# A change to a kernel

A Trainium2 kernel in raw Bass. Each change is traced through the code before it is run; then its result is given, and at the end why.

## The inputs

From the reference program:

~~~python
D_MODEL = 1024
BATCH = 1
SEQ = 512
DEPTH = 1
NSA_HEADS = 8
NSA_KV_GROUPS = 2
NSA_HPG = NSA_HEADS // NSA_KV_GROUPS
NSA_HEAD_DIM = 64
CMP_BLOCK = 32
CMP_STRIDE = 16
CMP_HIDDEN = 256
SLC_BLOCK = 64
SLC_COUNT = 16
WINDOW = 512
Q_BLOCK = 128
ROPE_THETA = 500000.0
ROPE_DIM = NSA_HEAD_DIM // 4
RET_HEADS = 4
RET_HEAD_DIM = 128
RET_CHUNK = 128
RET_ROT_BASE = 10000.0
MLP_HIDDEN = 4 * D_MODEL
NORM_EPS = 1e-6
NEG = -1e30
BIG = 1e30
NSA_Q_W = NSA_HEADS * NSA_HEAD_DIM
NSA_KV_W = NSA_KV_GROUPS * NSA_HEAD_DIM
RET_W = RET_HEADS * RET_HEAD_DIM
IN_SIZES = (NSA_Q_W, NSA_KV_W, NSA_KV_W, NSA_KV_W, NSA_KV_W, NSA_KV_W, NSA_KV_W, 3 * NSA_HEADS,
            RET_W, RET_W, RET_W, RET_W, D_MODEL, D_MODEL)
IN_WIDTH = sum(IN_SIZES)
CHUNK = 64
HEAD_DIM = 64
FOX_HEADS = 8
DSA_HEADS = 8
IDX_HEADS = 8
IDX_DIM = 32
TOPK_MAX = 256
ROPE_FRACTION = 4
D_FF = 2816
N_SUBLAYERS = 3
FOX_WIDTH = FOX_HEADS * HEAD_DIM
DSA_WIDTH = DSA_HEADS * HEAD_DIM
D_IN = sum(IN_SIZES_2)
def setup_inputs(seed=0):
    out = dict(first_inputs(seed))
    for name, value in second_inputs(seed + 1).items():
        if name != "x":
            out[name + "_2"] = value
    return out
def setup_inputs(seed=0):
    import zlib
    import numpy as np
    out = dict(_drawn_inputs(seed))
    spreads = {}
    factors = {'norm_mix': 3.777,
     'cmp_pos_k': 8.0,
     'cmp_pos_v': 3.876,
     'norm_mlp': 3.072,
     'norm_final': 2.802,
     'ada_b_2': 3.493,
     'norm_g_2': 4.241,
     'fox_f_bias_2': 64.0,
     'fox_qk_g_2': 8.0,
     'dsa_qk_g_2': 8.0}
    for name, (base, spread) in spreads.items():
        noise = np.random.default_rng([zlib.crc32(name.encode()), seed]).standard_normal(out[name].shape)
        drawn = base * np.exp(spread * noise) if base else spread * noise
        out[name] = jnp.asarray(drawn.astype(out[name].dtype))
    for name, factor in factors.items():
        out[name] = (out[name] * factor).astype(out[name].dtype)
    return out
~~~

## The kernel

This version passes the check below. Parts that the changes do not touch are left out, as marked.

~~~python
import math
from contextlib import ExitStack
import numpy as np
import concourse.bass as bass
from concourse import mybir
F32 = mybir.dt.float32
F32R = mybir.dt.float32r
I32 = mybir.dt.int32
ALU = mybir.AluOpType
ACT = mybir.ActivationFunctionType
AX = mybir.AxisListType.X
P = 128
S = 512
# ... lines 14 to 40 left out
def weight_stream():
    at, n = {}, 0
    for name, count in (("nsa", 10), ("rq", 4), ("cmpk", 4), ("rk", 4), ("cmpv", 4), ("rvg", 8), ("mixb1", 12), ("mixa1", 12), ("out1", 8),
# ... lines 44 to 47 left out
        at[name] = n
        n += count
    return at, n
AT, N_SLABS = weight_stream()
def proj_blocks():
    rope = lambda t, i, trig, perm, scale=1.0: ("rope", t, i, trig, perm, scale)
    nsa = [("B", W1["q"] + 128 * b, 256, True, [rope("qT", 2 * b + c, 0, C_PN, 0.125) for c in range(2)]) for b in range(2)]
# ... lines 55 to 72 left out
def plan_projection(blocks):
    chunks, per_block = [], []
    for n, b in enumerate(blocks):
        mine = []
        if b[0] in "BT":
            for c in b[4]:
                if c[0] in ("rope", "norm", "normrope"):
                    mine.append(len(chunks))
                    chunks.append(c)
        per_block.append(mine)
    turns = []
    for n in range(len(blocks) + 2):
# ... lines 85 to 89 left out
        if not any(kind == "ms" for kind, _ in now):
            now.sort(key=lambda turn: chunks[turn[1]][0] == "normrope")
        turns.append(now)
    return chunks, turns
def mix_kernel(nc, T, out):
    with ExitStack() as ctx:
# ... lines 96 to 99 left out
        def sb(name, shape, dt=F32, at=None):
            size = int(np.prod(shape[1:])) * 4
            if at is None:
                at = used[0]
                used[0] += (size + 31) // 32 * 32
                assert used[0] <= 229344, used[0]
            return nc.alloc_sbuf_tensor_at(name, list(shape), dt, offset=at)
# ... lines 107 to 118 left out
        t4 = lambda name, at, n=4, dt=F32: sb(name, [P, n, S], dt, R + at * KB)
        rqT, rkT, qT, srg, kvT, rv = (t4(n, a) for n, a in (("rqT", 0), ("rkT", 8), ("qT", 16), ("srg", 24),
# ... lines 121 to 193 left out
        P3 = [st, tmp, trig[:, :, :, :].rearrange("p a b n -> p (a b) n")]
# ... lines 195 to 197 left out
        BUF = dict(rqT=rqT, rkT=rkT, qT=qT, srg=srg, kvT=kvT, rv=rv, vrow=vrow, fqT=fqT, fkT=fkT, dqT=dqT, fv=fv,
                   iqT=iqT, ikT=ikT, dkT=dkT)
        ps = ctx.enter_context(nc.psum_tensor("ps", [P, 8, S], F32))
# ... lines 201 to 256 left out
        PEND = dict(zip(BL, [*list(P0.values())[1:], p]))
        GEND = dict(zip(BL, [*list(G0.values())[1:], g]))
        post_event, last_event = {}, {}
        for name in BL:
            p = P0[name]
            for turn in PLAN[name][1]:
                for kind, v in turn:
# ... lines 264 to 268 left out
        for name in BL:
            for v in range(len(PLAN[name][0])):
                SLOT_FREE[name, v] = slot_event.get(v % 4, -1) + 1
# ... lines 272 to 274 left out
        for name in BL:
            for turn in PLAN[name][1]:
                for kind, v in turn:
# ... lines 278 to 282 left out
        N_ROPE, ROPE_SLOT, ROPE_BANK, ROPE_OUT, SLOT_TURNED = {}, {}, {}, {}, {}
        turned = {}
        for name in TWO_PASS:
            v, g = 0, G0[name]
            for b in BL[name]:
                for c, chunk in enumerate(b[4] if b[0] == "B" else ()):
                    if chunk[0] == "rope":
                        if v >= TWO_PASS[name]:
                            continue
                        N_ROPE[name, v], ROPE_SLOT[name, v], ROPE_BANK[name, v] = len(N_ROPE), c, (g + c) % 4
                        SLOT_TURNED[name, v] = turned.get(c, 0)
# ... lines 294 to 300 left out
        for name, blocks in BL.items():
            g, s = G0[name], AT[name]
            for b in blocks:
                s += {"A": 2, "B": 2, "K": 1, "W": 4}.get(b[0], 0)
                for x in range(n_out[b[0]]):
                    if x == {"A": 3, "B": 1, "K": 0, "W": 3}.get(b[0]):
# ... lines 307 to 314 left out
        TAIL = dict(out1=2, down1=3, f1down1=2, out2=2)
        X_BEFORE_DOWN = dict(out1=8, down0=16, down1=24, f1down0=40, f1down1=48, out2=56, f2down0=64, f2down1=72)
        H_NORM = {0: 0, 1: 1, 3: 2, 4: 3, 5: 4}
        GAIN = {0: vec[:, V_MIX:V_MIX + 8], 1: vec[:, V_MLP:V_MLP + 8], 3: gfin, 4: geff[:, 8:16], 5: geff[:, 16:24]}
        SHIFT = {3: mod[:, 0:8], 4: mod[:, 24:32], 5: mod[:, 48:56]}
        QKG = {0: V2_FQ, 1: V2_FK, 2: V2_DQ, 3: V2_DK}
        DOWN_K = dict(down0=16, down1=16, f1down0=12, f1down1=10, f2down0=12, f2down1=10, out1=8, out2=8)
        for d, name in enumerate(X_BEFORE_DOWN):
            for m in range(KD):
                DOWN_DONE[name, m] = (dn_done, 7 * d + m + 1) if m < KD - 1 else (w_used, AT[name] + DOWN_K[name])
        def one_done(done, name, n, c, slab):
            return (done, n + (5 if name[-1] == "2" else 1)) if c == 0 else (w_used, AT[name] + 3 * n + slab)
        UNITS1 = [(i, cc, b) for i in range(NT) for cc in range(2) for b in range(3)]
# ... lines 328 to 333 stand in the diff
        TURNS2 = [sum(BLOCKS2[:u]) for u in range(len(UNITS2) + 1)]
        FILL2 = [0, 2, 4, 4, 4, 4, 6, 8, 10, 12, 14, 16, 17, 19, 20, 21, 22, 23, 24]
        N_SELECT = 2 + 2 * (TOPK // 8)
        SELECTED = [0, 0, 4, 12, 20, 28, 38, 48, 58, 67, 76, 83, 89, 95, 102, 102, 102, 102, 102]
        at_qk, at_max, at_exp, at_nrm, at_tr, at_pt, at_pv, at_hi, at_done = (
            {ph: sem(f"{ph}_{w}") for ph in ("nsa", "fd")} for w in ("qk", "max", "exp", "nrm", "tr", "pt", "pv", "hi", "done"))
        mb_g, mb_p, mb_sig, mb_m = (sem(n) for n in ("mb_g", "mb_p", "mb_sig", "mb_m"))
        ma_g, ma_p, ma_sig, ma_m, ma_t, ma_hi = (sem(n) for n in ("ma_g", "ma_p", "ma_sig", "ma_m", "ma_t", "ma_hi"))
        masks_ready = sem("masks_ready")
        fd_rcp, fd_scaled = sem("fd_rcp"), sem("fd_scaled")
        BLOCK_ORDER = {"mixb1": (0, 1, 2, 3), "mixa2": (0, 3, 2, 1)}
        BRANCH = {"mixb1": [(0, 0), (0, 1), (1, 0), (1, 1), (0, 2), (1, 2), (2, 0), (2, 1), (2, 2), (3, 0), (3, 1), (3, 2)],
                  "mixa2": [(n, q) for n in BLOCK_ORDER["mixa2"] for q in (0, 1)] + [(n, 2) for n in BLOCK_ORDER["mixa2"]]}
# ... lines 347 to 363 left out
        for i, hs in UNITS:
            SUMS.append(SUMS[-1] + len(hs))
# ... lines 366 to 372 left out
        def _(sp):
            def load_vectors():
                vectors = [(V_MIX, T["norm_mix"][0]), (V_MLP, T["norm_mlp"][0]), (V_FINAL, T["norm_final"]),
                           (V_G2, T["norm_g_2"][0].rearrange("s d -> (s d)")), (V_C, T["c_2"][0]), (V_ADAB, T["ada_b_2"][0])]
                for at, v in vectors:
                    n = v.shape[0] // P
                    sp.dma_start(rows[at:at + n, 0:P], v.rearrange("(r p) -> r p", p=P)).then_inc(ld_rows, 16)
                for at, v in ((V2_PEK, T["cmp_pos_k"][0]), (V2_PEV, T["cmp_pos_v"][0])):
                    sp.dma_start(rows[at:at + CMP_S, P:2 * P], v.rearrange("(s l) d -> s (l d)", l=2)).then_inc(ld_rows, 16)
                for at, v in ((V2_FQ, T["fox_qk_g_2"][0]), (V2_DQ, T["dsa_qk_g_2"][0])):
                    for half in range(2):
                        sp.dma_start(rows[at:at + 2, P + 64 * half:P + 64 * half + 64], v).then_inc(ld_rows, 16)
# ... lines 385 to 391 left out
            def load(s, src, after=None):
# ... lines 393 to 401 left out
                if len(src.shape) == 4:
                    for g in range(2):
                        dst = raw[:, slot, :].rearrange("p (k g n) -> p k g n", k=src.shape[1], g=2)[:, :, g, :]
                        sp.dma_start(dst, src[:, :, g, :]).then_inc(w_landed[slot], 16)
                    return
                for a in (0, 64):
                    dst = raw[a:a + 64, slot, :]
                    if len(src.shape) == 3:
                        dst = dst.rearrange("p (k n) -> p k n", k=src.shape[1])
# ... lines 411 to 449 left out
            def load_up(name, c0, ws):
                s0 = AT[name]
                per = 2 * len(ws)
                n = {"up0": 4, "up1": 4}.get(name, (6 if name.endswith("0") else 5))
# ... lines 454 to 520 left out
        def _(pool):
# ... lines 522 to 545 left out
            def fd_attention():
                for r in range(1, len(UNITS2) + 3):
                    if r - 1 < len(UNITS2):
                        u = r - 1
                        pool.wait_ge(fd_rcp, u + 1)
                        for h in range(2):
                            w = P3[u % 3][:, h, 0:BLOCKS2[u] * P]
# ... lines 553 to 565 left out
        def _(pe):
# ... lines 567 to 604 left out
            def token_sums(src, bank, first, last):
                for t in range(NT):
                    mm = pe.matmul(ps[:, bank, t:t + 1], src[:, t * P:t * P + P], cst[:, C_MEAN:C_MEAN + 1],
                                   start=first and t == 0, stop=last, skip_group_check=True)
                return mm
            def spread(n, bank):
                for t in range(NT):
                    mm = pe.matmul(ps[:, bank, t * P:t * P + P], root[:, n, t:t + 1].broadcast_to([P, P]), ident,
# ... lines 613 to 624 left out
            def projection(name, hn):
# ... lines 626 to 630 left out
                def bank(x):
# ... lines 632 to 638 left out
                def post_products(n):
                    nonlocal p
                    for kind, v in turns[n]:
# ... lines 642 to 649 left out
                        else:
# ... lines 651 to 657 left out
                            if (name, v) in N_ROPE:
                                pe.wait_ge(rope_lo, N_ROPE[name, v] + 1)
                                turn, half = permr[:, perm - C_PN:perm - C_PN + P], ROPE_SLOT[name, v]
                                pe.matmul(ps[:, 4 + p % 4, :], turn, ropehi[:, half, :], start=True, stop=False)
                                pe.matmul(ps[:, 4 + p % 4, :], turn, ropelo[:, half, :], start=False, stop=True)\
                                  .then_inc(pj_post, 1)
                                p += 1
                                continue
# ... lines 666 to 668 left out
                for n in range(len(blocks) + 2):
                    if n < len(blocks):
                        b = blocks[n]
                        if b[0] == "B":
                            banks = [bank(g)]
                            for q in range(2):
                                pe.wait_ge(w_split, s + 1)
                                hi, lo = slab(s)
                                for x in range(8):
# ... lines 678 to 681 left out
                                    if c == len(banks):
                                        banks.append(bank(g + 1))
                                    cc = slice(P * c, P * c + P)
                                    mm = three(ps[:, banks[c], :], hi[:, k, cc], lo[:, k, cc], hhi[:, kk, :], hlo[:, kk, :],
# ... lines 686 to 690 left out
                            for c in range(2):
                                if b[4][c][0] in ("rope", "norm", "normrope"):
                                    out_of.append(g + c)
                            g += 2
                        elif b[0] == "A":
                            banks = []
                            for q in range(2):
                                pe.wait_ge(w_split, s + 1)
                                hi, lo = slab(s)
                                for t in range(NT):
                                    if q == 0:
                                        banks.append(bank(g + t))
# ... lines 703 to 712 left out
                        elif b[0] == "W":
                            banks = []
                            for q in range(4):
                                pe.wait_ge(w_split, s + 1)
                                hi, lo = slab(s, 2)
                                for t in range(NT):
                                    if q == 0:
                                        banks.append(bank(g + t))
# ... lines 721 to 734 left out
                            continue
                        elif b[0] == "G":
                            pe.wait_ge(wsm_ready, 1)
                            w, bk = b[1], bank(g)
# ... lines 739 to 747 left out
                            bk = bank(g + 1)
# ... lines 749 to 753 left out
                            continue
                        elif b[0] == "N":
                            pe.wait_ge(wsm_ready, 2)
                            w, bk = b[1], bank(g)
# ... lines 758 to 762 left out
                        elif b[0] == "R":
                            pe.wait_ge(pj_ev, GEND["fox"])
                            w, bk = b[1], bank(g)
# ... lines 766 to 770 left out
                        elif b[0] == "T":
                            pe.wait_ge(pj_ev, g - 1)
                            pe.matmul(ps[:, bank(g), :], cst[:, C_DUP:C_DUP + P], dkv, start=True, stop=True).then_inc(pj_mm, 1)
                            for x, src in ((1, ikrow), (2, dkv)):
                                bk = bank(g + x)
                                for t in range(NT):
                                    rows_ = src[:, t, :] if x == 1 else src[:, t * P:t * P + P]
                                    mm = pe.transpose(ps[:, bk, t * P:t * P + P], rows_, ident)
# ... lines 779 to 781 left out
                        else:
                            pe.wait_ge(w_split, s + 1)
                            hi, lo = slab(s, KD)
                            bk = bank(g)
# ... lines 786 to 791 left out
            def head_sum(h):
                pe.wait_ge(rt_ev, h + 1)
                for t in range(NT):
                    mm = pe.matmul(ps[:, 5, NT * h + t:NT * h + t + 1], SQ[h][:, t * P:t * P + P],
                                   cst[:, C_HD128:C_HD128 + 1], start=True, stop=True)
                mm.then_inc(rt_sum, 1)
            def root_spread(h):
                pe.wait_ge(rt_rcp, h + 1)
                for t in range(NT):
                    mm = pe.matmul(ps[:, 3 + h % 2, t * P:t * P + P], root[:, h, t:t + 1].broadcast_to([P, P]), ident,
                                   start=True, stop=True)
                mm.then_inc(rt_spread, 1)
            def retention():
# ... lines 805 to 813 left out
                for x in range(16 + 2):
# ... lines 815 to 822 left out
                    if x % NT == 2 and 6 <= x:
                        head_sum(x // NT - 1)
                    if x % NT == 0 and 8 <= x:
                        root_spread(x // NT - 2)
# ... lines 827 to 839 left out
            def compress_out():
# ... lines 841 to 843 left out
                for kv in range(2):
                    for hc in range(2):
                        at = (2 * kv + hc) * 64
                        mm = pe.transpose(ps[:, 7, at:at + 62], hidrow[0:62, kv, P * hc:P * hc + P], cst[0:62, C_ID:C_ID + 62])
# ... lines 848 to 899 left out
                        pe.wait_ge(mb_sig, before + 2 * n + c + 1)
                    if name == "mixb1" and (n, step) == (0, 2):
                        pe.wait_ge(*outs_ready)
                hi, lo = slab(s)
                rhi, rlo = (hhi, hlo) if step < 2 else outs
                for k in range(k0, k1):
                    kk = 4 * step + k if step < 2 else k
                    mm = three(ps[:, branch_bank(name, n, c, step), :], hi[:, k, P * c:P * c + P], lo[:, k, P * c:P * c + P],
                               rhi[:, kk, :], rlo[:, kk, :], kk == 0, kk == (7 if step < 2 else 3))
                if k1 == 4 and k1 > k0:
                    if c == 1:
                        mm.then_inc(w_used, 1)
                    elif step > 0:
                        mm.then_inc((mb_g, mb_p)[step - 1], 1)
# ... lines 914 to 926 stand in the diff
                    if j == 0:
                        pe.wait_ge(at_nrm["nsa"], u + 1)
                        if u == 0:
                            pe.wait_ge(rt_m, 4)
                    if t >= 2:
                        pe.wait_ge(at_pt["nsa"], t - 1)
                    for p in range(2):
                        for g in range(2):
                            mm = pe.transpose(ps[0:nk, 3 + t % 2, (2 * g + p) * P:(2 * g + p + 1) * P],
                                              P3[u % 3][:, 2 * p + g, j * P:j * P + nk], ident)
                    mm.then_inc(at_tr["nsa"], 1)
                def values(u, j):
                    i, cc, b = UNITS1[u]
                    t, nk = TURNS1[u] + j, min(P, WIDTH1[u])
                    if u % 6 == 0 and u > 0:
                        pe.wait_ge(at_done["nsa"], u // 6)
                    pe.wait_ge(at_pt["nsa"], t + 1)
                    for g in range(2):
                        v = vcmp[0:N_CMP, 64 * g:64 * g + 64] if b == 0 else \
                            vrow[:, j, 128 * (b - 1) + 64 * g:128 * (b - 1) + 64 * g + 64]
                        mm = pe.matmul(ps[64 * g:64 * g + 64, 5, 256 * cc:256 * cc + 256], v,
                                       SQ[t % 4][0:nk, 256 * g:256 * g + 256], start=b == 0,
                                       stop=b == 2 and j == BLOCKS1[u] - 1)
                    mm.then_inc(at_pv["nsa"], 1)
                def branch_b(d, k0, k1):
                    branch("mixb1", d, k0, k1, O1["b"], (rt_done, 4))
# ... lines 953 to 958 stand in the diff
                            head_sum(3)
                    half = (nb + 1) // 2
                    for part, blocks in enumerate((range(half), range(half, nb))):
                        if part == 1 and r < n:
                            score_pair(r, 1)
                            if r == 0:
                                root_spread(3)
                        for j in blocks:
                            turn(r - 2, j)
                        if r < n:
                            branch_b(r, 2 * part, 2 * part + 2)
                        for j in blocks:
                            values(r - 2, j)
            def mix_last(name, outs, outs_ready):
# ... lines 973 to 1004 left out
            def fd_attention():
                def score_pair(u, p):
                    kind, i, cc = UNITS2[u]
                    n, c, x = (i + 1) * P, 2 * cc + p, 4 * u + 2 * p
                    if x >= 2:
                        pe.wait_ge(at_exp["fd"], x - 1)
                    for g in range(2):
                        rows_ = slice(64 * g, 64 * g + 64)
                        q, k = (fqT, fkT[rows_, c, 0:n]) if kind == "fox" else (dqT, dkT[rows_, 0, 0:n])
                        mm = pe.matmul(ps[:, (x + g) % 3, 0:n], q[rows_, c, i * P:(i + 1) * P], k, start=True,
                                       stop=kind == "dsa")
                        if kind == "dsa":
                            mm.then_inc(at_qk["fd"], 1)
                    if kind == "dsa":
                        return
                    for g in range(2):
                        h, rows_ = 2 * c + g, slice(64 * g, 64 * g + 64)
                        if x == 0:
                            pe.wait_ge(f_ready, g + 1)
                        pe.matmul(ps[:, (x + g) % 3, 0:n], selr[rows_, h:h + 1].broadcast_to([64, P]), FThl[rows_, 0:n],
                                  start=False, stop=True).then_inc(at_qk["fd"], 1)
                def turn(u, j):
                    t = TURNS2[u] + j
                    if j == 0:
                        pe.wait_ge(at_nrm["fd"], u + 1)
                        pe.wait_ge(fd_scaled, u + 1)
                    if t >= 2:
                        pe.wait_ge(at_pt["fd"], t - 1)
                    else:
                        pe.wait_ge(mb_sig, 8 + t + 1)
                    for p in range(2):
                        for g in range(2):
                            mm = pe.transpose(ps[:, 3 + t % 2, (2 * g + p) * P:(2 * g + p + 1) * P],
                                              P3[u % 3][:, 2 * p + g, j * P:j * P + P], ident)
                    mm.then_inc(at_tr["fd"], 1)
                def values(u, j):
                    kind, i, cc = UNITS2[u]
                    t = TURNS2[u] + j
                    if u % 2 == 0 and u > 0 and j == 0:
                        pe.wait_ge(at_done["fd"], u // 2)
                    pe.wait_ge(at_pt["fd"], t + 1)
                    if kind == "fox":
                        for p in range(2):
                            for g in range(2):
                                c = 2 * cc + p
                                v = fv[:, j, 64 * (2 * c + g):64 * (2 * c + g) + 64]
                                mm = pe.matmul(ps[64 * g:64 * g + 64, 5, P * c:P * c + P], v,
                                               SQ[t % 4][:, P * (2 * g + p):P * (2 * g + p) + P], start=j == 0 and p == 0,
                                               stop=j == i, skip_group_check=True)
                    else:
                        for g in range(2):
                            mm = pe.matmul(ps[64 * g:64 * g + 64, 5, 256 * cc:256 * cc + 256], dvrow[:, j, :],
                                           SQ[t % 4][:, 256 * g:256 * g + 256], start=j == 0, stop=j == i)
                    mm.then_inc(at_pv["fd"], 1)
# ... lines 1059 to 1062 left out
                for r in range(n + 2):
                    nb = BLOCKS2[r - 2] if r >= 2 else 0
# ... lines 1065 to 1069 left out
                    if r < n:
                        score_pair(r, 0)
                    half = (nb + 1) // 2
                    for part, blocks in enumerate((range(half), range(half, nb))):
                        if part == 1:
                            if 2 * r + 1 < len(UNITS):
                                index_unit(2 * r + 1)
                            if r < n:
                                score_pair(r, 1)
                        for j in blocks:
                            turn(r - 2, j)
                        filler(r, quarters * part // 2, quarters * (part + 1) // 2)
                        for j in blocks:
                            values(r - 2, j)
            def down(name, ahi, alo, ready, ready0, banks_free):
# ... lines 1085 to 1102 left out
                tail = TAIL.get(name, 1)
# ... lines 1104 to 1127 left out
            def up(h):
# ... lines 1129 to 1154 left out
                turn = lambda b: lambda: turn_modulation(b)
                turns = ({3: {1: lambda: (turn_modulation(0), late_sum(0)), 3: lambda: late_spread(0)}},
                         {0: {3: turn(1)}, 1: {3: turn(2)}, 3: {1: turn(3)}})[h]
                for i in range(4):
                    blocks(i, i == 0, turns.get(i, {}))
            def ffn_up(f, h, hn):
# ... lines 1161 to 1188 left out
                if f == 0 and h == 0:
                    turn = lambda b: lambda: turn_modulation(b)
                    turns = {0: {3: turn(4)}, 1: {3: turn(5)}, 3: {0: lambda: (late_sum(1), turn_modulation(6))},
                             4: {3: turn(7)}, 5: {0: lambda: late_spread(1), 3: turn(8)}}
                    for i in range(n):
                        blocks(i, i == 0, turns.get(i, {}))
# ... lines 1195 to 1267 left out
        def _(sc):
# ... lines 1269 to 1292 left out
            def norm(n, late=()):
                if n == 0:
# ... lines 1295 to 1303 left out
                    sc.activation(root[:, 0, :], early[:, 1:1 + NT], ACT.Sqrt, bias=col(C_EPS), scale=1.0 / D).then_inc(n_root, 1)
# ... lines 1305 to 1308 left out
                else:
                    e = STAT[n]
                    sc.activation(early[:, n + 2:n + 3], col(C_EPS), ACT.Sqrt)
                    for m in range(KD):
                        sc.wait_ge(x_ready, X_BEFORE_NORM[n] + m + 1)
                        sc.activation(SQUARES[m], xT[:, m, :], ACT.Square, scale=gtil[:, m:m + 1] if n == 3 else 1.0)\
# ... lines 1315 to 1330 left out
            def plain_highs(n, late):
                for m in range(KD):
                    sc.wait_ge(x_ready, X_BEFORE_NORM[n] + m + 1)
                    sc.activation(hhi[:, m, :], xT[:, m, :], ACT.Identity, scale=GAIN[n][:, m:m + 1]).then_inc(n_hi, 1)
# ... lines 1335 to 1339 left out
            def projection(name, hooks={}):
# ... lines 1341 to 1344 left out
                for n in range(len(BL[name]) + 2):
                    if n in hooks:
                        hooks[n]()
                    if n < len(BL[name]):
# ... lines 1349 to 1375 left out
                        for c in (b[4] if b[0] in "BT" else ()):
# ... lines 1377 to 1386 left out
                            else:
                                if SLOT_FREE[name, v]:
                                    sc.wait_ge(pj_dve, SLOT_FREE[name, v])
                                scale = c[5] if c[0] == "rope" else 1.0
                                a = sc.activation(st[:, v % 4, :], o, ACT.Copy, scale=scale)
# ... lines 1392 to 1396 left out
                                if (name, v) in N_ROPE:
                                    if SLOT_TURNED[name, v]:
                                        sc.wait_ge(pj_post, SLOT_TURNED[name, v])
                                    sc.activation(ropehi[:, ROPE_SLOT[name, v], :], o, ACT.Copy, scale=scale)\
# ... lines 1401 to 1429 left out
                    if n < len(BL[name]):
                        for _ in range({"A": 2, "B": 2, "K": 1, "W": 2}.get(BL[name][n][0], 0)):
# ... lines 1432 to 1437 left out
                for h in range(4):
                    sc.wait_ge(rt_pv, 4 * h + 4)
                    sc.activation(SQ[h], ps[:, 3 + h % 2, :], ACT.Square).then_inc(rt_ev, 1)
                    sc.activation(rkT[:, h, :], ps[:, 3 + h % 2, :], ACT.Copy)
                    sc.wait_ge(rt_sum, h + 1)
                    sc.activation(root[:, h, :], ps[:, 5, NT * h:NT * h + NT], ACT.Sqrt, bias=col(C_EPS)).then_inc(rt_root, 1)
                retention_high(0)
            def shift_dmas(kv):
                for g in range(2):
                    src = kvT[64 * g:64 * g + 64, kv, :]
                    sc.dma_start(kshift[0:64, g, :], src).then_inc(cm_shift, 16)
                    sc.dma_start(kshift[64:128, g, 0:S - 1], src[:, 1:S]).then_inc(cm_shift, 16)
            def nsa_attention():
                def exponentials(u, p):
                    for g in range(2):
                        h = 2 * p + g
                        x = 4 * u + h
# ... lines 1455 to 1461 stand in the diff
                    sc.wait_ge(at_tr["nsa"], t + 1)
                    if t >= 4:
                        sc.wait_ge(at_pv["nsa"], t - 3)
                    sc.activation(SQ[t % 4][0:nk, :], ps[0:nk, 3 + t % 2, :], ACT.Copy).then_inc(at_pt["nsa"], 1)
                def outputs(i):
                    sc.wait_ge(at_pv["nsa"], TURNS1[6 * i + 6])
                    sc.activation(O1["a"][0][:, :, i * P:(i + 1) * P], ps[:, 5, :].rearrange("p (c n) -> p c n", c=4),
                                  ACT.Copy).then_inc(at_hi["nsa"], 1)
                n = len(UNITS1)
                for r in range(n + 2):
                    if r >= 8 and r % 6 == 2:
                        outputs(r // 6 - 1)
                    nb = BLOCKS1[r - 2] if r >= 2 else 0
                    half = (nb + 1) // 2
                    for part, blocks in enumerate((range(half), range(half, nb))):
# ... lines 1477 to 1480 left out
                    for h in {0: (1,), 1: (2,), 2: (3,)}.get(r, ()):
                        retention_high(h)
                    if r < n:
# ... lines 1484 to 1486 left out
                        if step == 1:
# ... lines 1488 to 1490 left out
                            sc.activation(branch_gate("mixb1", m, c), ps[:, 6 + c, :], ACT.Tanh, scale=0.5).then_inc(mb_sig, 1)
# ... lines 1492 to 1505 left out
            def fd_attention():
                def exponentials(u, p):
                    n = BLOCKS2[u] * P
                    for g in range(2):
                        h = 2 * p + g
                        x = 4 * u + h
                        sc.wait_ge(at_max["fd"], x + 1)
                        if u >= 3 and h == 0:
                            sc.wait_ge(at_tr["fd"], TURNS2[u - 2])
                        sc.activation(P3[u % 3][:, h, 0:n], ps[:, x % 3, 0:n], ACT.Exp, scale=-1.0,
                                      bias=nmax[:, u % 4, h:h + 1], accum_out=ssum[:, u % 4, h:h + 1]).then_inc(at_exp["fd"], 1)
                def normalise(u):
                    sc.wait_ge(fd_rcp, u + 1)
                    for h in range(2, 4):
                        w = P3[u % 3][:, h, 0:BLOCKS2[u] * P]
                        a = sc.activation(w, w, ACT.Copy, scale=rcpg[:, u % 4, h:h + 1])
# ... lines 1522 to 1533 left out
                def index_relu(u):
# ... lines 1535 to 1539 left out
                    sc.activation(rel[u % 2][:, :, 0:w], ps[:, 6:8, 0:w], ACT.Relu, scale=32 ** -0.5).then_inc(ix_relu, 1)
                def filled(units):
                    for d in units:
# ... lines 1543 to 1545 left out
                        if step == 1:
                            sc.wait_ge(*branch_done(mb_g, "mixa2", n, c, 1))
                            sc.activation(branch_gate("mixa2", n, c), ps[:, branch_bank("mixa2", n, c, 1), :], ACT.Tanh,
                                          scale=0.5).then_inc(mb_sig, 1)
                n = len(UNITS2)
                for r in range(n + 2):
                    nb = BLOCKS2[r - 2] if r >= 2 else 0
# ... lines 1553 to 1557 left out
                    half = (nb + 1) // 2
                    for part, blocks in enumerate((range(half), range(half, nb))):
# ... lines 1560 to 1569 left out
            def forget():
# ... lines 1571 to 1574 left out
                sc.activation(e, e, ACT.Exp, scale=-1.0).then_inc(f_l, 1)
# ... lines 1576 to 1608 left out
            def ffn_up(f, h):
                u0 = 22 * f + 12 * h
                def chunks(i, units=(0, 0)):
                    at = lambda c, k: i * 2 + (u0 + c + k)
# ... lines 1613 to 1622 left out
                    for c in range(2):
                        sc.wait_ge(ff_m2, at(c, 1))
# ... lines 1625 to 1647 left out
            def small_weights(count, parts):
                for lo, src in parts:
                    sc.dma_start(wsm[:, :, lo:lo + src.shape[2]], src).then_inc(ld_wsm, 16)
# ... lines 1651 to 1737 left out
        def _(v_):
# ... lines 1739 to 1931 left out
                link(ve.tensor_copy(blkhi[:, :, :], blkf))
                ve.tensor_tensor(blklo[:, :, :], blkf, blkhi[:, :, :].bitcast(F32), ALU.subtract).then_inc(cm_blk, 1)
            def compress_hidden(kv):
                ve.wait_ge(cm_sig, kv + 1)
                ve.tensor_tensor(hidrow[0:62, kv, :], ps[0:62, 0, 0:256], hidrow[0:62, kv, :], ALU.mult).then_inc(cm_hid, 1)
            def compress_out():
                ve.wait_ge(cm_turn, 1)
                ve.tensor_copy(hidc[:, :, :, :].rearrange("p v c n -> p (v c n)").rearrange("p (a n) -> p a n", a=4)[:, :, 0:62],
                               ps[:, 7, 0:256].rearrange("p (a n) -> p a n", a=4)[:, :, 0:62]).then_inc(cm_hidT, 1)
                ve.memset(kcmpT[:, N_CMP:32], 0.0).then_inc(cm_done, 1)
                ve.wait_ge(cm_out, 1)
                ve.tensor_copy(kcmpT[:, 0:N_CMP], ps[:, 7, 0:N_CMP]).then_inc(cm_done, 1)
                ve.tensor_copy(vcmp[0:N_CMP, :], ps[0:N_CMP, 7, P:2 * P]).then_inc(cm_done, 1)
            def nsa_attention():
# ... lines 1946 to 1956 stand in the diff
                def normalise(u):
                    i, cc, b = UNITS1[u]
                    q = rcpg[:, u % 4, :]
                    gate = gates[:, i, :].rearrange("p (g c b) -> p c g b", g=2, c=4)[:, 2 * cc:2 * cc + 2, :, b]
                    ve.wait_ge(at_exp["nsa"], 4 * u + 4)
                    link(ve.reciprocal(q, ssum[:, u % 4, :]))
                    q22 = q.rearrange("p (c g) -> p c g", c=2)
                    link(ve.tensor_tensor(q22, q22, gate, ALU.mult))
                    for h in range(4):
                        w = P3[u % 3][:, h, 0:WIDTH1[u]]
                        ins = ve.tensor_scalar(w, w, q[:, h:h + 1], None, ALU.mult)
                    ins.then_inc(at_nrm["nsa"], 1)
                def outputs(i):
                    ve.wait_ge(at_hi["nsa"], i + 1)
# ... lines 1971 to 1973 left out
                def branch_b(d):
                    (n, step), c = BRANCH["mixb1"][d // 2], d % 2
                    if step < 2:
                        return
                    ve.wait_ge(*branch_done(mb_p, "mixb1", n, c, 2))
                    ve.wait_ge(mb_sig, 2 * n + c + 1)
                    ve.scalar_tensor_tensor(out=partb[:, 2 * n + c, :], in0=branch_gate("mixb1", n, c), scalar=1.0, in1=ps[:, 6 + c, :],
                                            op0=ALU.add, op1=ALU.mult).then_inc(mb_m, 1)
                ve.wait_ge(masks_ready, 1)
                ve.wait_ge(pj_ev, GEND["nsa"])
                first = gates[:, 0, :].rearrange("p (h b) -> p h b", b=3)[:, :, 0]
                link(ve.tensor_scalar(first, first, col(C_AV), None, ALU.mult))
                n = len(UNITS1)
                for r in range(n + 2):
                    if r >= 8 and r % 6 == 2:
                        outputs(r // 6 - 1)
                    if r < n:
                        maxima(r, 0)
                        if r == 0:
                            retention_root(3)
                    if 1 <= r <= n:
                        normalise(r - 1)
                    if r < n:
                        maxima(r, 1)
                        if r == 0:
                            retention_scale(3)
                        branch_b(r)
                outputs(3)
            def mix_last(name, part, hi, lo):
                b8 = 8 if name[-1] == "2" else 0
                for n in range(4):
                    if n >= 1:
                        ve.wait_ge(mx_ready, b8 + 2 * n)
                    for c in range(2):
                        ve.wait_ge(ma_sig, b8 + 2 * n + c + 1)
                        ve.wait_ge(*one_done(ma_p, name, n, c, 3))
                        ve.tensor_tensor(tmp[:, c, :], ps[:, c, :], st[:, c, :], ALU.mult).then_inc(ma_m, 1)
                    for c in range(2):
                        ve.wait_ge(ma_m, b8 + 2 * n + c + 1)
                        ve.scalar_tensor_tensor(out=tmp[:, c, :], in0=part[2 * n + c], scalar=0.5, in1=tmp[:, c, :],
# ... lines 2014 to 2018 left out
            def fd_attention():
                def maxima(u, p):
                    for g in range(2):
                        h = 2 * p + g
                        ve.wait_ge(at_qk["fd"], 4 * u + h + 1)
                        if u >= 4 and h == 0:
                            ve.wait_ge(at_exp["fd"], 4 * (u - 3))
                        kind, i, cc = UNITS2[u]
                        n = BLOCKS2[u] * P
                        if kind == "dsa" and h == 0:
                            ve.wait_ge(ix_sel, i + 1)
                        scores = ps[:, (4 * u + h) % 3, 0:n]
                        mask = cmask[:, S - n:S] if kind == "fox" else sel[:, i, 0:n].bitcast(F32)
                        ve.tensor_tensor_reduce(scores, scores, mask, -1.0, -2.0 * NEG, ALU.add, ALU.min,
                                                nmax[:, u % 4, h:h + 1]).then_inc(at_max["fd"], 1)
                def normalise(u):
                    q = rcpg[:, u % 4, :]
                    ve.wait_ge(at_exp["fd"], 4 * u + 4)
# ... lines 2037 to 2052 left out
                for r in range(n + 2):
# ... lines 2054 to 2056 left out
                    if r < n:
                        maxima(r, 0)
# ... lines 2059 to 2066 left out
                    if r < n:
                        maxima(r, 1)
# ... lines 2069 to 2127 left out
            def down(name, scale=None, n=None):
                for m in range(KD):
# ... lines 2130 to 2135 left out
                    if scale is None:
                        ve.tensor_tensor(xT[:, m, :], xT[:, m, :], ps[:, m, :], ALU.add).then_inc(x_ready, 1)
                    else:
                        ve.scalar_tensor_tensor(out=xT[:, m, :], in0=ps[:, m, :], scalar=scale[:, m:m + 1], in1=xT[:, m, :],
# ... lines 2140 to 2159 left out
            def modulation_sum(b):
# ... lines 2161 to 2167 left out
                mine = slice(24 * j, 24 * j + 24)
                ve.wait_ge(mod_summed, b + 1)
                link(ve.tensor_tensor(mod[:, mine], mod[:, mine], vec[:, V_ADAB + 24 * j:V_ADAB + 24 * j + 24], ALU.add))
# ... lines 2171 to 2177 left out
            def up(h):
                counts, unit = ((MOD_UP0, 0), (MOD_UP1, 24))[h]
                sums = ({12: 0}, {2: 1, 6: 2, 13: 3})[h]
                for n in range(16):
                    c, at = n % 4, 16 * h + n + 1
                    ve.wait_ge(up_relu, at)
                    if n >= 4:
                        ve.wait_ge(up_ready, at - 4)
# ... lines 2186 to 2190 left out
                    ve.wait_ge(up_hi, at)
# ... lines 2192 to 2199 left out
            def ffn_up(f, h):
                u0 = 22 * f + 12 * h
                def chunks(i, first=False, middle=lambda: None):
                    at = lambda c: i * 2 + (u0 + c + 1)
                    for c in range(2):
                        ve.wait_ge(ff_sig, at(c))
                        ve.tensor_tensor(tmp[:, c, :], ps[:, c, :], st[:, c, :], ALU.mult).then_inc(ff_m1, 1)
                    middle()
                    for c in range(2):
# ... lines 2209 to 2212 left out
                        ve.wait_ge(ff_m1, at(c))
# ... lines 2214 to 2216 left out
                    for c in range(2):
                        ve.wait_ge(ff_hi, at(c))
# ... lines 2219 to 2242 left out
            def ffn(f, scale):
                for h in range(2):
# ... lines 2245 to 2248 left out
                    down(f"f{f + 1}down{h}", scale, 4 if f == 0 and h == 1 else None)
# ... lines 2250 to 2305 left out
def constants():
# ... lines 2307 to 2313 left out
    for at, width, rot in ((C_PN, 64, 16), (C_PR, 128, 128), (C_PI, 32, 8)):
        half = rot // 2
        for m in range(P):
            d = m % width
            if d < half:
                c[m + half, at + m] = -1.0
            elif d < rot:
                c[m - half, at + m] = 1.0
# ... lines 2322 to 2351 left out
def kernel(**inputs):
# ... lines 2353 to 2358 left out
    tensors = {name: nc.dram_tensor(f"in_{name}", a.shape, mybir.dt.from_np(a.dtype), kind="ExternalInput").ap()
# ... lines 2360 to 2364 left out
~~~

## The check

Each version is built for the chip and then run in the instruction-level simulator with its race detector on. The run must end, and the outputs must be finite and agree with the reference within bounds. A version can fail by a data race, a semaphore race, a deadlock, NaN or inf, wrong values, a read of memory that it has not written, or a refusal by the build. The simulator fills memory that was never written with NaN and refuses most reads of bytes that still belong to an earlier tile.

## Change 1, to the kernel above

~~~diff
--- before.py
+++ after.py
@@ -328,6 +328,24 @@
         BLOCKS1 = [1 if b == 0 else i + 1 for i, cc, b in UNITS1]
         TURNS1 = [sum(BLOCKS1[:u]) for u in range(len(UNITS1) + 1)]
         WIDTH1 = [N_CMP if b == 0 else (i + 1) * P for i, cc, b in UNITS1]
+        WHOLE1 = [WIDTH1[u] <= 256 and (u < 2 or BLOCKS1[u - 2] <= 2) for u in range(len(UNITS1))] + [False] * 2
+        SCORE1, SCORE1_FREE = [], []
+        next_bank, last_use = 0, {}
+        for u in range(len(UNITS1)):
+            for h in range(4):
+                bank, at = (next_bank + h % 2, 256 * (h // 2)) if WHOLE1[u] else (next_bank + h, 0)
+                SCORE1.append((bank % 3, at))
+            for p in range(2):
+                mine = range(4 * u + 2 * p, 4 * u + 2 * p + 2)
+                SCORE1_FREE.append(max(last_use.get(SCORE1[x][0], 0) for x in mine))
+                if not WHOLE1[u]:
+                    last_use.update({SCORE1[x][0]: x + 1 for x in mine})
+            if WHOLE1[u]:
+                last_use.update({SCORE1[x][0]: x + 1 for x in range(4 * u, 4 * u + 4)})
+            next_bank += 2 if WHOLE1[u] else 4
+        def score1(ps, u, h, n):
+            bank, at = SCORE1[4 * u + h]
+            return ps[:, bank, at:at + n]
         UNITS2 = [("fox", i, cc) for i in reversed(range(NT)) for cc in range(2)]
         UNITS2 += [("dsa", i, cc) for i in range(NT) for cc in range(2)]
         BLOCKS2 = [i + 1 for _, i, _ in UNITS2]
@@ -914,13 +932,13 @@
             def nsa_attention():
                 def score_pair(u, p):
                     i, cc, b = UNITS1[u]
-                    n, x = WIDTH1[u], 4 * u + 2 * p
-                    if x >= 2:
-                        pe.wait_ge(at_exp["nsa"], x - 1)
+                    n = WIDTH1[u]
+                    if SCORE1_FREE[2 * u + p]:
+                        pe.wait_ge(at_exp["nsa"], SCORE1_FREE[2 * u + p])
                     for g in range(2):
                         rows_ = slice(64 * g, 64 * g + 64)
                         k = kcmpT[rows_, 0:32] if b == 0 else kvT[rows_, 1 + b, 0:n]
-                        pe.matmul(ps[:, (x + g) % 3, 0:k.shape[-1]], qT[rows_, 2 * cc + p, i * P:(i + 1) * P], k,
+                        pe.matmul(score1(ps, u, 2 * p + g, k.shape[-1]), qT[rows_, 2 * cc + p, i * P:(i + 1) * P], k,
                                   start=True, stop=True).then_inc(at_qk["nsa"], 1)
                 def turn(u, j):
                     t, nk = TURNS1[u] + j, min(P, WIDTH1[u])
@@ -953,6 +971,20 @@
                 n = len(UNITS1)
                 for r in range(n + 2):
                     nb = BLOCKS1[r - 2] if r >= 2 else 0
+                    if WHOLE1[r]:
+                        score_pair(r, 0)
+                        score_pair(r, 1)
+                        if r == 0:
+                            head_sum(3)
+                        for j in range(nb):
+                            turn(r - 2, j)
+                        branch_b(r, 0, 2)
+                        if r == 0:
+                            root_spread(3)
+                        branch_b(r, 2, 4)
+                        for j in range(nb):
+                            values(r - 2, j)
+                        continue
                     if r < n:
                         score_pair(r, 0)
                         if r == 0:
@@ -1455,7 +1487,7 @@
                         sc.wait_ge(at_max["nsa"], x + 1)
                         if u >= 3 and h == 0:
                             sc.wait_ge(at_tr["nsa"], TURNS1[u - 2])
-                        sc.activation(P3[u % 3][:, h, 0:WIDTH1[u]], ps[:, x % 3, 0:WIDTH1[u]], ACT.Exp, scale=-1.0,
+                        sc.activation(P3[u % 3][:, h, 0:WIDTH1[u]], score1(ps, u, h, WIDTH1[u]), ACT.Exp, scale=-1.0,
                                       bias=nmax[:, u % 4, h:h + 1], accum_out=ssum[:, u % 4, h:h + 1]).then_inc(at_exp["nsa"], 1)
                 def copy_turned(u, j):
                     t, nk = TURNS1[u] + j, min(P, WIDTH1[u])
@@ -1946,11 +1978,11 @@
                 def maxima(u, p):
                     for g in range(2):
                         h = 2 * p + g
-                        ve.wait_ge(at_qk["nsa"], 4 * u + h + 1)
+                        ve.wait_ge(at_qk["nsa"], 4 * u + (4 if WHOLE1[u] else h + 1))
                         if u >= 4 and h == 0:
                             ve.wait_ge(at_exp["nsa"], 4 * (u - 3))
                         i, cc, b = UNITS1[u]
-                        scores = ps[:, (4 * u + h) % 3, 0:WIDTH1[u]]
+                        scores = score1(ps, u, h, WIDTH1[u])
                         mask = col(C_CMP + 32 * i, N_CMP) if b == 0 else cmask[:, S - WIDTH1[u]:S]
                         ve.tensor_tensor_reduce(scores, scores, mask, -1.0, -2.0 * NEG, ALU.add, ALU.min,
                                                 nmax[:, u % 4, h:h + 1]).then_inc(at_max["nsa"], 1)
~~~

### Trace

1. The diff, hunk by hunk.
 - Hunk 1 adds `WHOLE1`, `SCORE1`, `SCORE1_FREE` and `score1(ps, u, h, n)`: which of PSUM banks 0-2 and which column offset (0 or 256) a unit's four score tiles take, and the `at_exp` count that frees the banks.
 - Hunk 2, PE `score_pair`: the wait `x - 1` becomes `SCORE1_FREE[2 * u + p]`; the output becomes `score1(...)`.
 - Hunk 3, PE loop: for whole units both pairs come first, then all turns, both branch parts, then values; `head_sum(3)` and `root_spread(3)` are repositioned at r = 0.
 - Hunk 4, ScalarE `exponentials`: the input becomes `score1`.
 - Hunk 5, VectorE `maxima`: the `at_qk` wait becomes `4 * u + 4` for whole units; `scores` becomes `score1`.

2. Tables. With NT = 4 and the order (i, cc, b) there are 24 units. Widths repeat 31, n, n with n = 128, 256, 384, 512. `WHOLE1` holds for units 0-11, and for unit 12 (width 31, `BLOCKS1[10]` = 2). Unit 15 has width 31 but `BLOCKS1[13]` = 3, so it is false; 18 and 21 are false likewise. `[False] * 2` covers r = 24 and 25, so `WHOLE1[r]` stays in range.
 - Unit 0: h0 (bank 0, col 0), h1 (1, 0), h2 (0, 256), h3 (1, 256). Unit 1 starts at bank 2: banks 2, 0, 2, 0. Unit 2 starts at 4: banks 1, 2, 1, 2.
 - Widths reach 256 and the offset is 256, so columns end at 512 at most. The b = 0 matmul writes 32 columns, 256..288, and 31 are read. All are within one 2 KiB bank.

3. Does PE overwrite scores still in use? Unit 0 has frees 0, 0. After it `last_use` is bank 0 → 3, bank 1 → 4. Unit 1 uses banks 2 and 0 and waits `at_exp` ≥ 3, which covers h0 and h2, the two tiles of bank 0. Unit 2 uses banks 1 and 2: max(4, unit 1's bank 2 at 7) = 7. Both tiles of each reused bank have been exponentiated, so this closes.
 - Transition: unit 12 has next_bank 24, banks 0 and 1, last uses 51 and 52; unit 11 left bank 2 at 48. Unit 13 starts at 26: pair 0 on banks 2, 0 waits 51; pair 1 on banks 1, 2 waits max(52, 53) = 53. These equal the old x - 1 values.

4. Do the two row tiles of a pair share a bank? g = 0 uses rows 0-63 and g = 1 rows 64-127, which are different row tiles. h % 2 selects the bank, so g = 0 and g = 1 land in different banks; h0 and h2 share a bank but also share rows 0-63. Every matmul is `start=True, stop=True`, so clearing the bank's written bits spoils no accumulation. Closed.

5. Deadlock at r = 0? ScalarE retention waits `rt_sum` 4 from `head_sum(3)` before its NSA exponentials. PE issues both score pairs before `head_sum(3)`, but their frees are 0, so neither waits on `at_exp`. VectorE `maxima(0, 0)` waits `at_qk` ≥ 4, given before `head_sum(3)`; `retention_root(3)` then feeds `root_spread(3)`, which PE reaches after `branch_b(0, 0, 2)`. `turn(0, 0)` waits `rt_m` 4 at r = 2. No cycle appears.

6. Deadlock in a middle round, r = 9 (unit 7 turned, nb = 2)? Unit 9 starts at 18: banks 0, 1. Unit 8 used banks 1, 2 with last uses 35, 36, so PE waits `at_exp` ≥ 35, from ScalarE's unit 8, whose maxima need only `at_qk` 36 from the previous round. Both turns precede the values: the second, t + 1, needs `at_pt` ≥ t, so copies through t - 1, an earlier unit. A copy waits `at_pv` ≥ t - 3, also earlier rounds' values. The `SQ[t % 4]` slots therefore suffice. ScalarE's calls between its loop headers are left out; the waits inside the printed functions give no cycle.

7. PE against VectorE in one bank. h2 is written into h0's bank, so VectorE must not touch h0 while PE writes h2. `ve.wait_ge(at_qk["nsa"], 4 * u + (4 if WHOLE1[u] else h + 1))` holds VectorE until all four matmuls have completed. That pair closes.

8. ScalarE against VectorE in one bank: is h2's maximum ordered after h0's exponential? VectorE order in round r is `maxima(r, 0)`, `normalise(r - 1)`, `maxima(r, 1)`. Take r = 1, banks 2 and 0:
 - `maxima(1, 0)` h0 reads and writes bank 2 cols 0..127 in place and raises `at_max` to 5. ScalarE `exponentials(1, 0)` needs `at_max` ≥ 5 and reads bank 2 cols 0..127 for h0.
 - VectorE continues with h1 in bank 0, then `normalise(0)`, which waits `at_exp` ≥ 4: unit 0 only.
 - `maxima(1, 1)` h2 waits `at_qk` ≥ 8 (already met) and has no `at_exp` wait, since `u >= 4 and h == 0` is false. It reads and writes bank 2 cols 256..383.
 Nothing makes this wait for `at_exp` 5. The same holds for h3 against h1's exponential in bank 0.

9. Does some other chain supply that order? In round 5, `normalise(4)` waits `at_exp` ≥ 20, while unit 5's h0 exponential is the 21st; `maxima(5, 0)` waits `at_exp` ≥ 8. PE gives unit 5's `at_qk` before any of its exponentials. So neither path carries it. In the old layout h2 had bank (4u + 2) % 3, different from h0's, and h3's reuse of h0's bank went through PE's wait of x - 1 = 4u + 1, which did order it after h0's exponential. The new layout drops that link: `SCORE1_FREE` for pair 1 equals pair 0's.

10. Do disjoint columns excuse it? The Trainium skill's PSUM page states that a bank × 32-partition quadrant touched by two engines at once is a collision even at different columns, ScalarE with VectorE included, and that it must be guarded by bank. All 128 partitions are used by both, so every quadrant is shared. VectorE's access here is also a write.

11. Weighing. Bank reuse by PE, row tiles, turns, the transition at unit 13 and the r = 0 handoff close. Units 0-12 each leave VectorE's h2 and h3 maxima unordered with ScalarE's h0 and h1 exponentials in the same banks. No finite wrong value or stop is met earlier in the printed lines. The forecast is a race reported as a PSUM bank conflict; the doubt is whether `normalise` keeps the accesses apart in time and whether the detector counts disjoint columns of one bank.

Verdict before the run: it fails with a data race (chance of passing: 35 in 100).

### Result

The version failed with a data race.

~~~text
PsumBankConflict: PSUM bank conflict (core 0): DVE READ(ps) and the earlier Activation READ(ps) both use PSUM bank 0, partitions 0-31, and nothing orders them: the earlier instruction is Activation instruction #142 and engine DVE is only synchronized with Activation instructions through #140.
Prior Instruction I-10387 : ACT Activation wait:S[nsa_max]>=1 out=[dt.float32@st_113_set:[[2048, 128], [1, 31]], dt.float32@ssum_132_set:[[16, 128], [1, 1]]] in=[dt.float32@ps_set:[[4096, 128], [1, 31]], dt.float32@nmax_131_set:[[16, 128], [1, 1]], -1, 0] func=ActivationFunctionType.Exp  update:S[nsa_exp]++1
Current Instruction I-13096 : DVE TENSOR_TENSOR_REDUCE_ADD_MIN wait:S[nsa_qk]>=4 out=[dt.float32@ps_set+256:[[4096, 128], [1, 31]], dt.float32@nmax_131_set+2:[[16, 128], [1, 1]]] in=[dt.float32@ps_set+256:[[4096, 128], [1, 31]], dt.float32@cst_107_set+1152:[[1290, 128], [1, 31]], 2000000000000000000000000000000, -1] isa_opcode=174 verify=True op_name=TENSOR_TENSOR_REDUCE_ADD_MIN rd1_en=True subdim=0 shape=CustomDveShape.TTSS imm2=0.0 row=1 perf_max=0 stateful=False 
~~~

## Trying a fix

Step 8 found this fault: the DVE reduction at column 256 waits only `nsa_qk` ≥ 4, unordered after Activation #142, unit 0's h0 exponential in bank 0. `maxima` can supply that order directly: h2 then waits for `at_exp` 4u + 1, h3 for 4u + 2.

~~~diff
--- before.py
+++ after.py
@@ -1980,4 +1980,6 @@
                         h = 2 * p + g
                         ve.wait_ge(at_qk["nsa"], 4 * u + (4 if WHOLE1[u] else h + 1))
+                        if WHOLE1[u] and h >= 2:
+                            ve.wait_ge(at_exp["nsa"], 4 * u + h - 1)
                         if u >= 4 and h == 0:
                             ve.wait_ge(at_exp["nsa"], 4 * (u - 3))
~~~

Each h2 or h3 reduction now follows the exponential of h0 or h1 in its bank, for units 0 to 12. PE's waits already order later units. The new risk is a cycle, but those exponentials need only maxima issued earlier, and the old PE wait of 4u + 1 put the first of them before the same maxima. Left-out ScalarE calls, likely in the order of the pairs, leave some doubt. Chance of passing: 90 in 100.

The patched version passed the check.

The run confirms the cure: h2 now follows h0's exponential and h3 follows h1's. The patched version was not run on a chip. It gives up the overlap of h0's exponential with h2's reduction and of h1's with h3's, and holds what VectorE issues after each wait; the packed layout stays. "those exponentials need only maxima issued earlier" is false: from u = 3, h0's also waits for `at_tr`. The argument against a cycle rests partly on left-out ScalarE loop lines, as the forecast said; the run shows that the patched version ends.

## Why change 1 failed

The deciding rule, in the message and the Trainium skill's PSUM page, is bank × quadrant, two reads included; disjoint columns do not separate two engines. That page reports wrong data and error 1004 for accesses that overlap in time, so a chip is exposed to harm. Before the change, a different bank protected h2, and PE's wait for `at_exp` ≥ `x - 1` protected h3.

The trace in hindsight. Steps 8 to 10 decided it. Step 8 worked the fault at unit 1; the message shows it at unit 0, with the same missing wait.

Step 6 is false in "whose maxima need only `at_qk` 36". `maxima(8, 0)` also waits `at_exp` ≥ 20, and `maxima(8, 1)` follows `normalise(7)`, which waits for 32. No cycle follows from these.

Step 2's "256..288" for 32 columns should be 256..287.

Steps 5 and 6 rest partly on left-out retention and ScalarE loop lines. The first result settles one half of step 11's doubt: the checker does count disjoint columns of one bank. The other half does not arise in the reported pair, since no `normalise` runs in round 0; step 9 had already answered it for later rounds. The patched version ran to its end with the same PE order.

To carry over. When a change packs two tiles into the same 32-partition quadrants of one PSUM bank at different columns, check that any two engines' accesses there, reads included, are ordered, whichever tile each touches.
